# A change to a kernel

A Trainium2 kernel in Tile. Each change is traced through the code before it is run; then its result is given, and at the end why.

## The inputs

From the reference program:

~~~python
D_MODEL = 1024
BATCH = 1
SEQ = 256
DEPTH = 2
GRID_W = 64
CTX_LEN = 256
HEAD_DIM = 64
EPS = 1e-6
ROPE_BASE = 10000.0
ROPE_PAIRS = HEAD_DIM // 4
Q_BLOCK = 128
DA_HEADS = 4
DA_QK = 2 * HEAD_DIM
DA_V = 2 * HEAD_DIM
GLA_HEADS = 4
GLA_DK = 64
GLA_DV = 128
GLA_RANK = 16
GLA_TAU = 16.0
GLA_CHUNK = 64
NA_HEADS = 8
NA_DIM = 64
NA_KR = 8
NA_KC = 16
BR_W = 512
D_FF = 4 * D_MODEL
IN_SPLITS = (DA_HEADS * DA_QK, DA_HEADS * DA_QK, DA_HEADS * DA_V,
             GLA_HEADS * GLA_DK, GLA_HEADS * GLA_DK, GLA_HEADS * GLA_DV, GLA_HEADS * GLA_DV, 2 * GLA_RANK,
             NA_HEADS * NA_DIM, NA_HEADS * NA_DIM, NA_HEADS * NA_DIM,
             D_MODEL, D_MODEL, D_MODEL)
N_IN = sum(IN_SPLITS)
kernel_name = "hybrid_diffattn_gla_natten_prefix_block"
_drawn_inputs = setup_inputs
def setup_inputs(seed: int = 0) -> dict:
    key = jax.random.key(seed)
    ks = jax.random.split(key, 32)
    f32 = jnp.float32
    nrm = lambda k, shape, s: jax.random.normal(k, shape, f32) * s
    d = D_MODEL
    return {
        'x': nrm(ks[0], (BATCH, SEQ, d), 1.0),
        'c': nrm(ks[1], (BATCH, d), 1.0),
        'ctx': nrm(ks[2], (BATCH, CTX_LEN, d), 1.0),
        'c_ctx': nrm(ks[3], (d,), 1.0),
        'w_mod': nrm(ks[4], (DEPTH, d, 6 * d), 0.5 * d ** -0.5),
        'b_mod': nrm(ks[5], (DEPTH, 6 * d), 0.02),
        'norm1_g': 1.0 + nrm(ks[6], (DEPTH, d), 0.02),
        'norm2_g': 1.0 + nrm(ks[7], (DEPTH, d), 0.02),
        'w_in': nrm(ks[8], (DEPTH, d, N_IN), d ** -0.5),
        'da_qn_g': 1.0 + nrm(ks[9], (DEPTH, HEAD_DIM), 0.02),
        'da_kn_g': 1.0 + nrm(ks[10], (DEPTH, HEAD_DIM), 0.02),
        'da_lambda': nrm(ks[11], (DEPTH, 4, HEAD_DIM), 0.1),
        'da_subln_g': 1.0 + nrm(ks[12], (DEPTH, DA_V), 0.02),
        'gla_a2': nrm(ks[13], (DEPTH, 2, GLA_RANK, GLA_HEADS * GLA_DK), GLA_RANK ** -0.5),
        'gla_a_b': nrm(ks[14], (DEPTH, 2, GLA_HEADS * GLA_DK), 0.1),
        'gla_gn_g': 1.0 + nrm(ks[15], (DEPTH, GLA_DV), 0.02),
        'na_qn_g': 1.0 + nrm(ks[16], (DEPTH, NA_DIM), 0.02),
        'na_kn_g': 1.0 + nrm(ks[17], (DEPTH, NA_DIM), 0.02),
        'na_rpb': nrm(ks[18], (DEPTH, NA_HEADS, 2 * NA_KR - 1, 2 * NA_KC - 1), 0.02),
        'w_br_da': nrm(ks[19], (DEPTH, BR_W, d), BR_W ** -0.5),
        'w_br_gla': nrm(ks[20], (DEPTH, BR_W, d), BR_W ** -0.5),
        'w_br_na': nrm(ks[21], (DEPTH, BR_W, d), BR_W ** -0.5),
        'w_out': nrm(ks[22], (DEPTH, d, d), d ** -0.5),
        'w_ff1': nrm(ks[23], (DEPTH, d, D_FF), d ** -0.5),
        'w_ff2': nrm(ks[24], (DEPTH, D_FF, d), D_FF ** -0.5),
    }
def setup_inputs(seed=0):
    import zlib
    import numpy as np
    out = dict(_drawn_inputs(seed))
    spreads = {}
    factors = {'norm1_g': 7.971,
     'norm2_g': 4.484,
     'da_qn_g': 8.0,
     'da_kn_g': 8.0,
     'da_lambda': 4.294,
     'da_subln_g': 64.0,
     'gla_a_b': 7.927,
     'gla_gn_g': 8.0,
     'na_qn_g': 8.0,
     'na_kn_g': 8.0,
     'na_rpb': 64.0}
    for name, (base, spread) in spreads.items():
        noise = np.random.default_rng([zlib.crc32(name.encode()), seed]).standard_normal(out[name].shape)
        drawn = base * np.exp(spread * noise) if base else spread * noise
        out[name] = __import__('jax').numpy.asarray(drawn.astype(out[name].dtype))
    for name, factor in factors.items():
        out[name] = (out[name] * factor).astype(out[name].dtype)
    return out
~~~

## The kernel

This version passes the check below. Parts that the changes do not touch are left out, as marked.

~~~python
import math
from contextlib import ExitStack
import numpy as np
import concourse.bacc as bacc
import concourse.bass as bass
import concourse.tile as tile
from concourse import bass_utils, mybir
from concourse.masks import make_identity
F32 = mybir.dt.float32
F32R = mybir.dt.float32r
I32 = mybir.dt.int32
U8 = mybir.dt.uint8
AF = mybir.ActivationFunctionType
ALU = mybir.AluOpType
AX = mybir.AxisListType
P = 128
D = 1024
KT = D // P
T = 256
NTOK = 512
DEPTH = 2
HD = 64
NH8 = 8
FF = 4 * D
EPS = 1e-6
GRID_W = 64
NA_KC = 16
NA_KR = 8
OFF_DQ, OFF_DK, OFF_DV = 0, 512, 1024
OFF_GQ, OFF_GV, OFF_GG, OFF_GA = 1536, 2048, 2560, 3072
OFF_NQ, OFF_NK, OFF_NV = 3104, 3616, 4128
OFF_GATE = (4640, 5664, 6688)
RS = -1.0 / 8192.0
SA_BMOD, SA_N1, SA_N2, SA_W = 0, 48, 56, 64
SB_GQ, SB_GQP, SB_GK, SB_GKP = 0, 64, 128, 192
SB_LAM, SB_AB, SB_A2 = 256, 512, 1024
SB_SUB, SB_GN, SB_NQ, SB_NK, SB_W = 1536, 1537, 1538, 1539, 1540
NU, NRAW, NW = 58, 2, 3
DMA_US, DMA_LAT = 2.9, 2.2
def build(nc, tc, ctx, a):
    V, S, G, PE, SP = nc.vector, nc.scalar, nc.gpsimd, nc.tensor, nc.sync
    MULT, ADD, SUB = ALU.mult, ALU.add, ALU.subtract
    ALL = [0, 1, 2, 3]
    uid = [0]
    def nm(s):
        uid[0] += 1
        return f"{s}_{uid[0]}"
    ctx.enter_context(tc.manual_schedule())
    cpool = ctx.enter_context(tc.tile_pool(name="cpool", bufs=1))
    pool = ctx.enter_context(tc.tile_pool(name="pool", bufs=1))
    ppool = ctx.enter_context(tc.tile_pool(name="ppool", bufs=1, space=bass.MemoryType.PSUM))
    def const(name, shape, dtype=F32):
        return cpool.tile(shape, dtype, name=name, tag=name)
    def u(name, dtype=F32):
        return pool.tile([P, 512], dtype, name=nm(name), tag="u", bufs=NU)
    def small(name, shape, bufs=2):
        return pool.tile(list(shape), F32, name=nm(name), tag=f"sm_{name}", bufs=bufs)
    PS = {"g": 4, "s": 2, "t": 1, "o": 1}
    def psum(tag):
        return ppool.tile([P, 512], F32, name=nm("ps" + tag), tag=tag, bufs=PS[tag])
    def mm(out, lhsT, rhs, start, stop):
        PE.matmul(out, lhsT, rhs, start=start, stop=stop)
    def rsqrt(dst, x, tmp):
        V.tensor_scalar(dst.bitcast(I32), x.bitcast(I32), -0.5, 1597463007.0, MULT, ADD)
        for thr in (3.0, 12.0, 768.0):
            V.tensor_tensor(tmp, dst, dst, MULT)
            V.tensor_tensor(tmp, tmp, x, MULT)
            V.scalar_tensor_tensor(dst, tmp, -thr, dst, ADD, MULT)
    plan = []
    st = {"dma": 0, "split": 0, "cur": 0, "live": 0, "raw": 0, "clock": 14.0, "dma_end": 12.0}
    raws, parts, arrival = {}, {}, {}
    units = []
    def plan_w(src, width=2048):
        c = len(plan)
        plan.append((src, width))
        for i in range(width // 1024):
            units.append((c, i))
    def plan_mod(src):
        units.append((len(plan), None))
        plan.append((src, 2048))
    def refill(force=False):
        while True:
            if st["dma"] < len(plan) and st["raw"] < NRAW:
                src, w = plan[st["dma"]]
                r = pool.tile([P, w], F32, name=nm("raw"), tag="raw", bufs=NRAW)
                SP.dma_start(r, src)
                raws[st["dma"]] = r
                st["dma_end"] = max(st["dma_end"], st["clock"]) + w / 2048 * DMA_US
                arrival[st["dma"]] = st["dma_end"] + DMA_LAT
                st["dma"] += 1
                st["raw"] += 1
                continue
            if st["split"] == len(units):
                return
            c, i = units[st["split"]]
            if c not in raws or not (force or arrival[c] <= st["clock"]):
                return
            force = False
            if i is not None:
                if st["live"] == NW:
                    return
                st["live"] += 1
                s = raws[c][:, i * 1024:(i + 1) * 1024]
                h = pool.tile([P, 1024], F32R, name=nm("wh"), tag="wh", bufs=NW)
                lo = pool.tile([P, 1024], F32R, name=nm("wl"), tag="wl", bufs=NW)
                S.activation(h, s, AF.Copy)
                V.tensor_tensor(lo, s, h.bitcast(F32), SUB)
                parts[st["split"]] = (h, lo)
                if (i + 1) * 1024 == plan[c][1]:
                    del raws[c]
                    st["raw"] -= 1
            st["split"] += 1
    def take():
        n = st["cur"]
        while st["split"] <= n:
            refill(True)
        st["cur"] += 1
        assert st["split"] > n
        c, i = units[n]
        return raws[c] if i is None else parts.pop(n)
    def retire(mod=False):
        if mod:
            del raws[units[st["cur"] - 1][0]]
            st["raw"] -= 1
        else:
            st["live"] -= 1
    jobs, done, deferred = [], set(), []
    def stream():
        while True:
            if not jobs or (jobs[0][1] is not None and jobs[0][1] not in done):
                yield None
                continue
            key, _, fn = jobs.pop(0)
            for t in fn():
                st["clock"] += t
                refill()
                yield t
                for d in list(deferred):
                    d[0] -= 1
                    if d[0] <= 0:
                        deferred.remove(d)
                        d[1]()
            done.add(key)
    gemm = stream()
    def advance(us):
        while us > 0:
            t = next(gemm)
            if t is None:
                return
            us -= t
    def drain(key):
        while key not in done:
            t = next(gemm)
            assert t is not None or key in done, key
    def weave(gen):
        for us in gen:
            st["clock"] += 0.7
            advance(us)
    def rotate(gens, k, us):
        gens, live = iter(gens), []
        while True:
            while len(live) < k:
                g = next(gens, None)
                if g is None:
                    break
                live.append(g)
                if len(live) < k:
                    break
            if not live:
                return
            for g in list(live):
                if next(g, 0) == 0:
                    live.remove(g)
                yield us
    ident = const("ident", [P, P])
    make_identity(nc, ident)
    ones = const("ones", [P, P])
    V.memset(ones, 1.0)
    rope = const("rope", [P, 2, 2, HD])
    tri = const("tri", [P, 4, P])
    ind = const("ind", [P, P])
    msk = const("msk", [P, 2, 2, P], U8)
    cc = const("cc", [P, KT, 2])
    sc = const("sc", [P, KT, 32])
    sa = [const(f"sa{l}", [P, SA_W]) for l in range(DEPTH)]
    mod = [const(f"mod{l}", [P, 48, 2]) for l in range(DEPTH)]
    scl = [[const(f"scl{l}{n}", [P, KT, 2]) for n in range(2)] for l in range(DEPTH)]
    amask = [const(f"amask{i}", [P, 2, 2, P]) for i in range(2)]
    zb = [[const(f"zb{i}{j}", [P, 512]) for j in range(2)] for i in range(4)]
    def mod_load(l, b):
        ts = []
        for i in range(4):
            t = u("wm")
            SP.dma_start(t, a["w_mod"][l, b][:, i * 512:(i + 1) * 512])
            ts.append(t.rearrange("p (k n) -> p k n", k=2))
        return ts
    def mod_mm(raw):
        ps = psum("t")
        for i in range(2):
            for g in range(4):
                PE.matmul(ps[32 * g:32 * g + 32, :256], sc[:, 2 * g + i, :], raw(2 * g + i), start=i == 0, stop=i == 1,
                          tile_position=(0, 32 * g))
        ev = pool.tile([P, 256], F32, name=nm("mev"), tag="mev", bufs=3)
        S.activation(ev, ps[:, :256], AF.Copy)
        return ev
    def mod_finish(l, b, ev):
        js = [b, KT + b] if b < 8 else [2 * b, 2 * b + 1]
        ps2 = psum("t")
        for i, j in enumerate(js):
            PE.transpose(ps2[:, i * P:(i + 1) * P], ev[:, i * P:(i + 1) * P], ident)
        for i, j in enumerate(js):
            m = mod[l][:, j, :]
            V.tensor_reduce(m, ps2[:, i * P:(i + 1) * P].rearrange("p (g r) -> p r g", g=4)[:, 0:2, :], AX.X, ADD)
            V.tensor_scalar(m, m, sa[l][:, SA_BMOD + j:SA_BMOD + j + 1], None, ADD)
            for n in range(2):
                k = j - (1 if n == 0 else 4) * KT
                if 0 <= k < KT:
                    g = sa[l][:, (SA_N1 if n == 0 else SA_N2) + k:][:, 0:1]
                    V.tensor_scalar(scl[l][n][:, k, :], m, 1.0, g, ADD, MULT)
                    V.tensor_scalar(scl[l][n][:, k, :], scl[l][n][:, k, :], RS, None, MULT)
    def mod_job(l, b, loaded=None):
        if loaded is None:
            plan_mod(a["w_mod"][l, b])
        def run():
            if loaded is None:
                raw = take().rearrange("p (k n) -> p k n", k=KT)
                ev = mod_mm(lambda k: raw[:, k, :])
                retire(mod=True)
            else:
                ev = mod_mm(lambda k: loaded[b][k // 2][:, k % 2, :])
            deferred.append([4, lambda: mod_finish(l, b, ev)])
            yield 1.0
        jobs.append((("mod", l, b), None, run))
    def flush():
        while deferred:
            deferred.pop(0)[1]()
    def norm_stat(acc, k, xk, ncol):
        sq = u("sq") if k else acc
        S.activation(sq[:, :ncol], xk[:, :ncol], AF.Square)
        if k:
            V.tensor_tensor(acc[:, :ncol], acc[:, :ncol], sq[:, :ncol], ADD)
    def norm_rms(acc, ncol):
        nt = ncol // P
        ps = psum("s")
        for t in range(nt):
            mm(ps[:, t * P:(t + 1) * P], acc[:, t * P:(t + 1) * P], ones, True, True)
        ms = small("ms", [P, 4])
        V.tensor_scalar(ms[:, :nt], ps.rearrange("p (t c) -> p t c", c=P)[:, :nt, 0], 1.0 / D, EPS, MULT, ADD)
        r = small("nr", [P, 4])
        tmp = small("nt", [P, 4])
        rsqrt(r[:, :nt], ms[:, :nt], tmp[:, :nt])
        rb = u("rb").rearrange("p (t c) -> p t c", c=P)
        V.tensor_copy(rb[:, :nt], r[:, :nt].unsqueeze(2).to_broadcast([P, nt, P]))
        return rb
    def norm_bcast(rb, ncol):
        pb = psum("o")
        for t in range(ncol // P):
            mm(pb[:, t * P:(t + 1) * P], rb[:, t, :], ident, True, True)
        return pb
    def split_pair(name, ncol):
        if ncol <= 256:
            t = u(name, dtype=F32R)
            return t[:, :ncol], t[:, 256:256 + ncol]
        return u(name, dtype=F32R), u(name, dtype=F32R)
    def split(z):
        h, lo = split_pair("sp", z.shape[-1])
        S.activation(h, z, AF.Copy)
        V.tensor_tensor(lo, z, h.bitcast(F32), SUB)
        return h, lo
    def norm_apply(l, n, k, xk, pb, ncol):
        y = u("hn")
        V.tensor_tensor(y[:, :ncol], xk[:, :ncol], pb[:, :ncol], MULT)
        j = (0 if n == 0 else 3) * KT + k
        for s in range(ncol // T):
            c = slice(s * T, (s + 1) * T)
            S.activation(y[:, c], y[:, c], AF.Identity, bias=mod[l][:, j, s:s + 1], scale=scl[l][n][:, k, s:s + 1])
        return split(y[:, :ncol])
    def norm_jobs(l, n, x, acc, ncol, h, mods, ld):
        rb = []
        def rms():
            rb.append(norm_rms(acc(), ncol))
            yield 0.1
        def apply():
            pb = norm_bcast(rb[0], ncol)
            h.extend(norm_apply(l, n, k, x[k], pb, ncol) for k in range(KT))
            yield 0.1
        half = (len(mods) + 1) // 2
        jobs.append(((l, "rms", n), None, rms))
        for m in mods[:half]:
            mod_job(*m, ld)
        jobs.append(((l, "apply", n), None, apply))
        for m in mods[half:]:
            mod_job(*m, ld)
    def mod_loads(mods):
        ld = {}
        def load():
            for m in mods:
                ld[m[1]] = mod_load(*m)
            yield 0.1
        if mods:
            jobs.append((("load", mods[0]), None, load))
        return ld
    def tok_job(key, src, h, parts_, evac):
        for c in range(2):
            plan_w(src[c])
        def run():
            pss = [psum("g") for _ in parts_]
            for k in range(KT):
                if k % 2 == 0:
                    pc = take()
                wh, wl = [p[:, (k % 2) * 512:(k % 2 + 1) * 512] for p in pc]
                for i, (ps, (t, c0, c1)) in enumerate(zip(pss, parts_)):
                    hh, hl = [x[:, t * P:(t + 1) * P] for x in h[k]]
                    mm(ps[:, c0:c1], hh, wh[:, c0:c1], k == 0, False)
                    mm(ps[:, c0:c1], hh, wl[:, c0:c1], False, False)
                    mm(ps[:, c0:c1], hl, wh[:, c0:c1], False, k == KT - 1)
                    if k == KT - 1:
                        evac(i, ps)
                    if k % 2 == 1 and i == len(parts_) - 1:
                        retire()
                    yield 0.65 * (c1 - c0) / 512
        jobs.append((key, None, run))
    def chan_mm(ps, w, kk, rhs, ncol, first, last):
        wh, wl = [p[:, kk * P:(kk + 1) * P] for p in w]
        rh, rl = [x[:, :ncol] for x in rhs]
        mm(ps[:, :ncol], wh, rh, first, False)
        mm(ps[:, :ncol], wh, rl, False, False)
        mm(ps[:, :ncol], wl, rh, False, last)
        return 0.65 * ncol / 512
    def heads_rms(zs, width):
        n, g = len(zs), 512 // width
        ss = small(f"ss{n * g}", [P, n * g])
        for i, z in enumerate(zs):
            sq = u("hsq")
            S.activation(sq, z, AF.Square)
            V.tensor_reduce(ss[:, i * g:(i + 1) * g], sq.rearrange("p (g w) -> p g w", w=width), AX.X, ADD)
            yield 0.6
        V.tensor_scalar(ss, ss, 1.0 / width, EPS, MULT, ADD)
        r = small(f"sr{n * g}", [P, n * g])
        tmp = small(f"st{n * g}", [P, n * g])
        rsqrt(r, ss, tmp)
        yield 2.0
        return r.rearrange("p (n g) -> p n g", g=g)
    def scale_heads(out, z, r, width):
        g = 512 // width
        V.tensor_tensor(out.rearrange("p (g w) -> p g w", w=width), z.rearrange("p (g w) -> p g w", w=width),
                        r.unsqueeze(2).to_broadcast([P, g, width]), MULT)
    def to_y(src, t0, gain, y):
        for half in range(2):
            ps = psum("t")
            for i in range(2):
                for s in range(2):
                    c = (2 * half + i) * P
                    PE.transpose(ps[:, (2 * i + s) * P:(2 * i + s + 1) * P], src[s][:, c:c + P], ident)
            for i in range(2):
                yh, yl = [x[:, t0 * P:(t0 + 2) * P] for x in y[2 * half + i]]
                p = ps[:, i * 2 * P:(i + 1) * 2 * P]
                S.activation(yh, p, AF.Copy, scale=gain)
                V.scalar_tensor_tensor(yl, p, gain, yh.bitcast(F32), MULT, SUB)
            yield 1.2
    def transpose_probs(e, n):
        ps = psum("t")
        for i in range(n):
            PE.transpose(ps[:, i * P:(i + 1) * P], e[:, i * P:(i + 1) * P], ident)
        pt = u("pt")
        S.activation(pt[:, :n * P], ps[:, :n * P], AF.Copy)
        return pt
    def kq_heads(j, q, k, kgain, out):
        ps = psum("t")
        for t in range(4):
            PE.transpose(ps[:, t * P:(t + 1) * P], k[t][:, j * P:(j + 1) * P], ident)
        kt = u("kT")
        S.activation(kt, ps, AF.Copy, scale=kgain)
        yield 1
        nt = len(q)
        ps = psum("t")
        for t in range(nt):
            PE.transpose(ps[:, t * P:(t + 1) * P], q[t][:, j * P:(j + 1) * P], ident)
        qz = zb[j % 4]
        for i in range(2):
            V.tensor_copy(qz[i][64 * i:64 * i + 64, :nt * P], ps[64 * i:64 * i + 64, :nt * P])
        out[j] = (kt, qz)
    def heads_units(q, k, kgain, unit):
        kq = {}
        nq = len(q)
        order = [kq_heads(0, q, k, kgain, kq)]
        for j in range(4):
            if j < 3:
                order.append(kq_heads(j + 1, q, k, kgain, kq))
            for t in range(nq):
                order.append(unit(j, t, kq))
        return order
    def da_attn(L, lam_init, y):
        l, sb, q, k, v = L["l"], L["sb"], L["dq"], L["dk"], L["dv"]
        nq = len(L["qt"])
        tab = []
        for (g0, g1, f) in ((SB_GQ, SB_GQP, RS * HD ** -0.5), (SB_GK, SB_GKP, RS)):
            t = small("ropet", [P, 2, 2, HD])
            V.tensor_tensor(t[:, 0], rope[:, 0], sb[:, g0:g0 + HD].unsqueeze(1).to_broadcast([P, 2, HD]), MULT)
            V.tensor_tensor(t[:, 1], rope[:, 1], sb[:, g1:g1 + HD].unsqueeze(1).to_broadcast([P, 2, HD]), MULT)
            t2 = t.rearrange("p a t d -> p (a t d)")
            V.tensor_scalar(t2, t2, f, None, MULT)
            gc = small("gainc", [P, HD])
            V.tensor_scalar(gc, sb[:, g0:g0 + HD], f, None, MULT)
            tab.append((t, gc))
        lp = small("lp", [P, 2, HD], 1)
        sl = sb[:, SB_LAM:SB_LAM + 4 * HD].rearrange("p (a b d) -> p a b d", a=2, b=2)
        V.tensor_tensor(lp, sl[:, :, 0], sl[:, :, 1], MULT)
        ls = small("ls", [P, 2], 1)
        V.tensor_reduce(ls, lp, AX.X, ADD)
        S.activation(ls, ls, AF.Exp)
        nlam = small("nlam", [P, 1], 1)
        V.scalar_tensor_tensor(nlam, ls[:, 1:2], -lam_init, ls[:, 0:1], ADD, SUB)
        gain = small("dgain", [P, 1], 1)
        V.tensor_scalar(gain, sb[:, SB_SUB:SB_SUB + 1], 0.5 * (1.0 - lam_init) * RS, None, MULT)
        yield 1.5
        drain((l, "dk"))
        r = yield from heads_rms(q + k, HD)
        h8 = lambda x: x.rearrange("p (h d) -> p h d", d=HD)
        h5 = lambda x: x.rearrange("p (h r f i) -> p h r f i", r=2, f=2, i=16)
        for i, z in enumerate(q + k):
            t = i if i < nq else i - nq
            tb, gc = tab[0 if i < nq else 1]
            scale_heads(z, z, r[:, i], HD)
            if t < 2:
                z2 = u("rope2")
                tb4 = tb.rearrange("p a t (r f i) -> p a t r f i", r=2, f=2)
                for f in range(2):
                    V.tensor_tensor(h5(z2)[:, :, :, f], h5(z)[:, :, :, 1 - f],
                                    tb4[:, 1, t, :, f].unsqueeze(1).to_broadcast([P, NH8, 2, 16]), MULT)
                V.tensor_tensor(h8(z), h8(z), tb[:, 0, t].unsqueeze(1).to_broadcast([P, NH8, HD]), MULT)
                V.tensor_tensor(z, z, z2, ADD)
                yield 2.5
            else:
                V.tensor_tensor(h8(z), h8(z), gc.unsqueeze(1).to_broadcast([P, NH8, HD]), MULT)
                yield 1.2
        o = [u("dao") for _ in range(nq)]
        def unit(h, t, kq):
            kt, qz = kq[h]
            lat = t < 2
            nk = 512 if lat else 256
            k0 = 0 if lat else 256
            st_ = small("dst", [P, 6], 6)
            e = [u("e1"), u("e2")]
            if lat:
                for i in range(2):
                    ps = psum("s")
                    mm(ps, qz[i][:, t * P:(t + 1) * P], kt, True, True)
                    V.tensor_reduce(st_[:, i:i + 1], ps, AX.X, ALU.max, negate=True)
                    S.activation(e[i], ps, AF.Exp, bias=st_[:, i:i + 1], scale=1.0, accum_out=st_[:, 2 + i:3 + i])
                    if i == 0:
                        yield 1
            else:
# ... lines 454 to 480 left out
    def na_attn(L, y):
        l, sb, q, k, v = L["l"], L["sb"], L["nq"], L["nk"], L["nv"]
        nq = len(L["qt"])
        drain((l, "nk"))
        kg = small("nag", [P, 1], 1)
# ... lines 486 to 494 left out
        def bias(j):
            tbs[j] = []
            for i in range(2):
                b = u("tb")[:, :384]
                G.dma_start(b, a["natb"][l, 2 * j + i])
                tbs[j].append(b)
# ... lines 501 to 563 left out
    def gla(L, y):
# ... lines 565 to 581 left out
        drain((l, "gv"))
        hrd = lambda x: x.rearrange("p (h r d) -> p h r d", h=4, r=2)
        bc = lambda x: x.rearrange("p (h d) -> p h d", h=4).unsqueeze(2).to_broadcast([P, 4, 2, HD])
        state = [u("S"), None, None, u("S")]
        G.memset(state[0][0:64, :], 0.0)
# ... lines 587 to 709 left out
    def start(l, h, mods):
        need_ctx = l < DEPTH - 1
        ncol = NTOK if need_ctx else T
        qt = ALL if need_ctx else [0, 1]
        full = lambda ts: [(t, 0, 512) for t in ts]
        wt = lambda g: [a["w_tok"][l, g, c] for c in range(2)]
        L = dict(l=l, h=h, ncol=ncol, qt=qt, need_ctx=need_ctx, m=[None] * KT, mh=[None] * KT)
        def load_sb():
            L["sb"] = pool.tile([P, SB_W], F32, name=nm("sb"), tag="sb", bufs=1)
            G.dma_start(L["sb"], a["sb"][l])
            yield 0.0
        jobs.append(((l, "sb"), None, load_sb))
        def copy_to(lst, cols=None):
            def f(i, ps):
                z = u("z")
                c0, c1 = cols[i][1:] if cols else (0, 512)
                S.activation(z[:, c0:c1], ps[:, c0:c1], AF.Copy)
                lst.append(z)
            return f
        def group(name, g, ts):
            L[name] = []
            tok_job((l, name), wt(g), h, full(ts), copy_to(L[name]))
        def mod_next():
            if mods:
                mod_job(*mods.pop(0))
        p = [(t, 0, 512) if t in qt else (t, 256, 512) for t in ALL]
        L["qk"] = []
        tok_job((l, "qk"), wt(3), h, p, copy_to(L["qk"], p))
        plan_w(a["w_ga"][l], 1024)
        def ga():
            w = take()
            ps = psum("g")
            for k in range(KT):
                yield chan_mm(ps, w, k, h[k], NTOK, k == 0, k == KT - 1)
            retire()
            L["gat"] = u("gat")
            S.activation(L["gat"], ps, AF.Copy)
        jobs.append(((l, "ga"), None, ga))
        L["sg"] = []
        def gate_evac(i, ps):
            t1 = u("sgt")
            S.activation(t1, ps, AF.Tanh, scale=0.5)
            z = u("sg")
            V.scalar_tensor_tensor(z, t1, 1.0, ps, ADD, MULT)
            L["sg"].append(z)
        group("gv", 4, ALL)
        tok_job((l, "gg"), wt(5), h, full(qt), gate_evac)
        for name, g, ts in (("dq", 0, qt), ("dk", 1, ALL), ("dv", 2, ALL)):
            group(name, g, ts)
            mod_next()
        def merge(bi, gi, name):
            m, mh = L["m"], L["mh"]
            def pair(j0):
                plan_w(a["w_gate"][l, gi, j0 // 2])
                plan_w(a["w_br"][l, gi, j0 // 2], 1024)
                def run():
                    y = L[name]
                    pg = []
                    t1 = []
                    for jj in range(2):
                        w = take()
                        ps = psum("g")
                        for k in range(KT):
                            yield chan_mm(ps, w, k, h[k], ncol, k == 0, k == KT - 1)
                        t = u("gt")
                        S.activation(t[:, :ncol], ps[:, :ncol], AF.Tanh, scale=0.5)
                        t1.append(t)
                        retire()
                    w = take()
                    for jj in range(2):
                        j = j0 + jj
                        pb = psum("g")
                        for k in range(4):
                            yield chan_mm(pb, w, jj * 4 + k, y[k], ncol, k == 0, k == 3)
                        t = t1[jj][:, :ncol]
                        if bi == 0:
                            m[j] = u("m")
                            V.scalar_tensor_tensor(m[j][:, :ncol], t, 1.0, pb[:, :ncol], ADD, MULT)
                        else:
                            V.scalar_tensor_tensor(t, t, 1.0, pb[:, :ncol], ADD, MULT)
                            V.tensor_tensor(m[j][:, :ncol], m[j][:, :ncol], t, ADD)
                        if bi == 2:
                            mh[j] = split(m[j][:, :ncol])
                    retire()
                return run
            for j0 in range(0, KT, 2):
                jobs.append(((l, "merge", bi, j0), (l, name), pair(j0)))
                mod_next()
        merge(0, 1, "y_gla")
        for name, g, ts in (("nq", 6, qt), ("nk", 7, ALL), ("nv", 8, ALL)):
            group(name, g, ts)
            mod_next()
        merge(1, 0, "y_da")
        merge(2, 2, "y_na")
        while mods:
            mod_next()
        return L
    def branches(L):
        l, ncol = L["l"], L["ncol"]
        lam_init = 0.8 - 0.6 * math.exp(-0.3 * l)
        new_y = lambda: [split_pair("y", ncol) for _ in range(4)]
        for name, f in (("y_gla", lambda y: gla(L, y)), ("y_da", lambda y: da_attn(L, lam_init, y)),
                        ("y_na", lambda y: na_attn(L, y))):
            L[name] = new_y()
            weave(f(L[name]))
            done.add((l, name))
    def finish(L, x, mods, tr):
        l, ncol, mh = L["l"], L["ncol"], L["mh"]
        last = l == DEPTH - 1
        NQ = 1 if last else 4
        MT = FF // P // NQ
        res, h2 = {}, []
        def mod_next():
            if mods:
                mod_job(*mods.pop(0))
        def residual(ps, k, j):
            for s in range(ncol // T):
                c = slice(s * T, (s + 1) * T)
                V.scalar_tensor_tensor(x[k][:, c], ps[:, c], mod[l][:, j, s:s + 1], x[k][:, c], MULT, ADD)
        for j in range(KT):
            if j % 2 == 0:
                plan_w(a["w_out"][l, j // 2])
            if j == 4:
                ld = mod_loads(tr)
            def out(j=j):
                if j == 0:
                    if l == 0:
                        x.extend(load_x(G))
                    res["acc"] = u("acc")
                w = take()
                ps = psum("g")
                for k in range(KT):
                    yield chan_mm(ps, w, k, mh[k], ncol, k == 0, k == KT - 1)
                retire()
                residual(ps, j, 2 * KT + j)
                norm_stat(res["acc"], j, x[j], ncol)
            jobs.append(((l, "out", j), None, out))
        norm_jobs(l, 1, x, lambda: res["acc"], ncol, h2, tr, ld)
        res["act"] = {}
        for qq in range(NQ):
            for m2 in range(MT // 2):
                gm = qq * MT + 2 * m2
                plan_w(a["w_ff1"][l, gm // 2])
                def ff1(gm=gm):
                    pss = [psum("g") for _ in range(2)]
                    first = gm == 0
                    if first:
                        w = [take(), take()]
                        for k in range(KT):
                            for i in range(2):
                                yield chan_mm(pss[i], w[i], k, h2[k], ncol, k == 0, k == KT - 1)
                    for i in range(2):
                        ps = pss[i]
                        if not first:
                            w = take()
                            for k in range(KT):
                                yield chan_mm(ps, w, k, h2[k], ncol, k == 0, k == KT - 1)
                        r1 = u("r1")
                        S.activation(r1[:, :ncol], ps[:, :ncol], AF.Relu)
                        V.tensor_tensor(r1[:, :ncol], r1[:, :ncol], r1[:, :ncol], MULT)
                        res["act"][gm + i] = split(r1[:, :ncol])
                        retire()
                jobs.append(((l, "ff1", gm), None, ff1))
                mod_next()
            for j0 in range(0, KT, 2):
                nq2 = 4 // NQ
                for q2 in range(nq2):
                    plan_w(a["w_ff2"][l, qq if NQ == 4 else q2, j0 // 2])
                def ff2(qq=qq, j0=j0, nq2=nq2):
                    pss = [psum("g"), psum("g")]
                    for q2 in range(nq2):
                        for i in range(2):
                            w = take()
                            for k in range(8):
                                yield chan_mm(pss[i], w, k, res["act"][(qq + q2) * 8 + k], ncol,
                                              q2 == 0 and k == 0, q2 == nq2 - 1 and k == 7)
                            retire()
                            if q2 < nq2 - 1:
                                continue
                            residual(pss[i], j0 + i, 5 * KT + j0 + i)
                            if qq == NQ - 1:
                                if last:
                                    SP.dma_start(a["out"][j0 + i], x[j0 + i][:, :T])
                                else:
                                    if j0 + i == 0:
                                        res["acc2"] = u("acc")
                                    norm_stat(res["acc2"], j0 + i, x[j0 + i], NTOK)
                jobs.append(((l, "ff2", qq, j0), None, ff2))
                if qq < NQ - 1:
                    mod_next()
        return res
    def load_x(eng):
        x = []
        for k in range(KT):
            t = u("x")
            eng.dma_start(t, a["xc"][k])
            x.append(t)
        return x
    S.dma_start(cc, a["cc"])
    x0 = load_x(S)
    for l in range(DEPTH):
        G.dma_start(sa[l], a["sa"][l])
    h, h1, x = [], [], []
    L0 = start(0, h, [(0, b) for b in range(8, 24)])
    res = finish(L0, x, [(1, b) for b in range(8)] + [(1, b) for b in range(18, 24)], [(1, b) for b in range(8, 13)])
    ld1 = mod_loads([(1, b) for b in range(13, 18)])
    norm_jobs(1, 0, x, lambda: res["acc2"], NTOK, h1, [(1, b) for b in range(13, 18)], ld1)
    L1 = start(1, h1, [])
    finish(L1, x, [], [])
    ld = {b: mod_load(0, b) for b in range(2)}
    refill()
    ld.update({b: mod_load(0, b) for b in range(2, 8)})
    V.memset(sc, 0.0)
    th = const("silu_t", [P, KT, 2])
    S.activation(th, cc, AF.Tanh, scale=0.5)
    V.tensor_scalar(th, th, 0.5, 0.5, MULT, ADD)
    V.tensor_tensor(sc[:, :, 0:2], th, cc, MULT)
    acc = u("acc")
    for k in range(KT):
        norm_stat(acc, k, x0[k], NTOK)
    evs = {}
    def mod_start(b):
        evs[b] = mod_mm(lambda k: ld[b][k // 2][:, k % 2, :])
    rb = norm_rms(acc, NTOK)
    mod_start(0)
    mod_start(1)
    pb = norm_bcast(rb, NTOK)
    mod_finish(0, 0, evs[0])
    next(gemm)
    for k in range(KT):
        if k + 2 < KT:
            mod_start(k + 2)
        if k + 1 < KT:
            mod_finish(0, k + 1, evs[k + 1])
        h.append(norm_apply(0, 0, k, x0[k], pb, NTOK))
        for _ in range(4):
            next(gemm)
    for dst, n in ((tri, "tri"), (ind, "ind"), (rope, "rope")):
        G.dma_start(dst, a[n])
    mskf = u("mskf")
    G.dma_start(mskf, a["msk"])
    V.tensor_copy(msk.rearrange("p h r c -> p (h r c)"), mskf)
    for t in amask:
        G.memset(t, 0.0)
    for pair_ in zb:
        for i in range(2):
            G.memset(pair_[i][64 * (1 - i):64 * (2 - i), :], 0.0)
    branches(L0)
    branches(L1)
    drain((1, "ff2", 0, 6))
def _consts():
    pos = np.arange(T)
    row = (pos // GRID_W).astype(np.float32)
    col = (pos % GRID_W).astype(np.float32)
    fr = (np.float32(10000.0) ** (-np.arange(16, dtype=np.float32) / np.float32(16))).astype(np.float32)
    ar, ac = row[:, None] * fr, col[:, None] * fr
    ca = np.concatenate([np.cos(ar), np.cos(ar), np.cos(ac), np.cos(ac)], 1)
    cb = np.concatenate([-np.sin(ar), np.sin(ar), -np.sin(ac), np.sin(ac)], 1)
    rope = np.stack([ca, cb]).astype(np.float32).reshape(2, 2, P, HD).transpose(2, 0, 1, 3)
    s, t = np.arange(P)[:, None], np.arange(P)[None, :]
    same = (s // 64) == (t // 64)
    tri = np.stack([same & (s <= t), same & (s >= t), same & (s > t), same & (s < t)], 1).astype(np.float32) / 16.0
    ind = np.where(same, np.float32(1.0 / 16), np.float32(0.0))
    m2 = np.stack([same & (s <= t), same & (s >= t)], 1).astype(np.float32)
    msk = np.broadcast_to(m2[:, None], (P, 2, 2, P)).reshape(P, 512).copy()
    return dict(rope=np.ascontiguousarray(rope), tri=np.ascontiguousarray(tri), ind=ind, msk=msk)
def _layout(i):
    c = np.ascontiguousarray
    o = {}
    xT, cT = i["x"][0].T, i["ctx"][0].T
    o["xc"] = c(np.concatenate([xT, cT], 1).reshape(KT, P, NTOK))
    o["cc"] = c(np.stack([i["c"][0], i["c_ctx"]], 1).reshape(KT, P, 2).transpose(1, 0, 2))
    wm = i["w_mod"].reshape(DEPTH, KT, P, 48, P).transpose(0, 3, 2, 1, 4)
    w1 = np.stack([wm[:, 0:8], wm[:, 8:16]], 4)
    w2 = np.stack([wm[:, 16::2], wm[:, 17::2]], 4)
    o["w_mod"] = c(np.concatenate([w1, w2], 1)).reshape(DEPTH, 24, P, KT * 2 * P)
    w_in = i["w_in"]
    def tok(off):
        w = w_in[:, :, off:off + 512].reshape(DEPTH, 2, 4, P, 512)
        return w.transpose(0, 1, 3, 2, 4).reshape(DEPTH, 2, P, 2048)
    o["w_tok"] = c(np.stack([tok(x) for x in (OFF_DQ, OFF_DK, OFF_DV, OFF_GQ, OFF_GV, OFF_GG, OFF_NQ, OFF_NK, OFF_NV)], 1))
    ga = w_in[:, :, OFF_GA:OFF_GA + 32].reshape(DEPTH, KT, P, 32).transpose(0, 2, 1, 3)
    o["w_ga"] = c(np.concatenate([ga] * 4, 3)).reshape(DEPTH, P, KT * P)
    g = np.stack([w_in[:, :, x:x + D] for x in OFF_GATE], 1).reshape(DEPTH, 3, KT, P, 4, 2, P)
    o["w_gate"] = c(g.transpose(0, 1, 4, 3, 5, 2, 6)).reshape(DEPTH, 3, 4, P, 2048)
    br = np.stack([i["w_br_da"], i["w_br_gla"], i["w_br_na"]], 1).reshape(DEPTH, 3, 4, P, 4, 2, P)
    o["w_br"] = c(br.transpose(0, 1, 4, 3, 5, 2, 6)).reshape(DEPTH, 3, 4, P, 1024)
    wo = i["w_out"].reshape(DEPTH, KT, P, 4, 2, P)
    o["w_out"] = c(wo.transpose(0, 3, 2, 4, 1, 5)).reshape(DEPTH, 4, P, 2048)
    f1 = i["w_ff1"].reshape(DEPTH, KT, P, 16, 2, P)
    o["w_ff1"] = c(f1.transpose(0, 3, 2, 4, 1, 5)).reshape(DEPTH, 16, P, 2048)
    f2 = i["w_ff2"].reshape(DEPTH, 4, 8, P, 4, 2, P)
    o["w_ff2"] = c(f2.transpose(0, 1, 4, 3, 5, 2, 6)).reshape(DEPTH, 4, 4, P, 2048)
    sa = np.zeros((DEPTH, P, SA_W), np.float32)
    sa[:, :, SA_BMOD:SA_BMOD + 48] = i["b_mod"].reshape(DEPTH, 48, P).transpose(0, 2, 1)
    sa[:, :, SA_N1:SA_N1 + KT] = i["norm1_g"].reshape(DEPTH, KT, P).transpose(0, 2, 1)
    sa[:, :, SA_N2:SA_N2 + KT] = i["norm2_g"].reshape(DEPTH, KT, P).transpose(0, 2, 1)
    o["sa"] = sa
    sb = np.zeros((DEPTH, P, SB_W), np.float32)
    perm = np.arange(HD).reshape(2, 2, 16)[:, ::-1].reshape(HD)
    sb[:, :, SB_GQ:SB_GQ + HD] = i["da_qn_g"][:, None, :]
    sb[:, :, SB_GQP:SB_GQP + HD] = i["da_qn_g"][:, None, perm]
    sb[:, :, SB_GK:SB_GK + HD] = i["da_kn_g"][:, None, :]
    sb[:, :, SB_GKP:SB_GKP + HD] = i["da_kn_g"][:, None, perm]
    sb[:, :, SB_LAM:SB_LAM + 256] = i["da_lambda"].reshape(DEPTH, 1, 256)
    ab = i["gla_a_b"].reshape(DEPTH, 2, 4, HD).transpose(0, 2, 1, 3)
    sb[:, :, SB_AB:SB_AB + 512] = ab.reshape(DEPTH, 1, 512)
    a2 = np.zeros((DEPTH, 2, 16, 4, 2, HD), np.float32)
    src = i["gla_a2"].reshape(DEPTH, 2, 16, 4, HD)
    for r in range(2):
        a2[:, r, :, :, r, :] = src[:, r]
    sb[:, 0:32, SB_A2:SB_A2 + 512] = a2.reshape(DEPTH, 32, 512)
    sb[:, :, SB_SUB] = i["da_subln_g"]
    sb[:, :, SB_GN] = i["gla_gn_g"]
    sb[:, :, SB_NQ] = np.concatenate([i["na_qn_g"]] * 2, 1)
    sb[:, :, SB_NK] = np.concatenate([i["na_kn_g"]] * 2, 1)
    o["sb"] = sb
    p = np.arange(P)
    r2, cq = p // GRID_W, p % GRID_W
    dd, mk = np.arange(6), np.arange(GRID_W)
    rr = dd[None, :] - 2 - r2[:, None] + NA_KR - 1
    c0 = np.clip(cq - NA_KC // 2, 0, GRID_W - NA_KC)
    inw = (mk[None, :] >= c0[:, None]) & (mk[None, :] < c0[:, None] + NA_KC)
    rc = np.clip(mk[None, :] - cq[:, None] + NA_KC - 1, 0, 2 * NA_KC - 2)
    tb = i["na_rpb"][:, :, rr[:, :, None], rc[:, None, :]]
    tb = np.where(inw[None, None, :, None, :], tb, np.float32(-1e30))
    o["natb"] = c(tb.reshape(DEPTH, NH8, P, 384).astype(np.float32, copy=False))
    return o
def kernel(**inputs):
    arrs = _layout({k: np.asarray(v) for k, v in inputs.items()})
    arrs.update(_consts())
    nc = bacc.Bacc("TRN2", target_bir_lowering=False, num_devices=1)
    a = {}
    for n, v in arrs.items():
        a[n] = nc.dram_tensor(n, v.shape, mybir.dt.from_np(v.dtype), kind="ExternalInput").ap()
    a["out"] = nc.dram_tensor("out", (KT, P, T), F32, kind="ExternalOutput").ap()
    with tile.TileContext(nc) as tc, ExitStack() as ctx:
        build(nc, tc, ctx, a)
    nc.finalize()
    r = bass_utils.run_bass_kernel_spmd(nc, [arrs], core_ids=[0])
    out = r.results[0]["out"]
    return np.ascontiguousarray(out.reshape(D, T).T)[None]
~~~

## The check

Each version is built for the chip and then run in the instruction-level simulator with its race detector on. The run must end, and the outputs must be finite and agree with the reference within bounds. A version can fail by a data race, a semaphore race, a deadlock, NaN or inf, wrong values, a read of memory that it has not written, or a refusal by the build. The simulator fills memory that was never written with NaN and refuses most reads of bytes that still belong to an earlier tile. Tile gives a tile its slot at its first write; tiles of one tag take their slots in the order in which the code first writes them, while other ready work may be reordered; a deadlock over slots is found when the kernel is built.

## Change 1, to the kernel above

~~~diff
--- before.py
+++ after.py
@@ -284,13 +284,10 @@
             pb = norm_bcast(rb[0], ncol)
             h.extend(norm_apply(l, n, k, x[k], pb, ncol) for k in range(KT))
             yield 0.1
-        half = (len(mods) + 1) // 2
         jobs.append(((l, "rms", n), None, rms))
-        for m in mods[:half]:
+        for m in mods:
             mod_job(*m, ld)
         jobs.append(((l, "apply", n), None, apply))
-        for m in mods[half:]:
-            mod_job(*m, ld)
     def mod_loads(mods):
         ld = {}
         def load():
@@ -911,11 +908,11 @@
         G.dma_start(sa[l], a["sa"][l])
     h, h1, x = [], [], []
     L0 = start(0, h, [(0, b) for b in range(8, 24)])
-    res = finish(L0, x, [(1, b) for b in range(8)] + [(1, b) for b in range(18, 24)], [(1, b) for b in range(8, 13)])
-    ld1 = mod_loads([(1, b) for b in range(13, 18)])
-    norm_jobs(1, 0, x, lambda: res["acc2"], NTOK, h1, [(1, b) for b in range(13, 18)], ld1)
+    res = finish(L0, x, [(1, b) for b in range(14)], [(1, b) for b in range(14, 17)])
+    t1 = [(1, b) for b in range(17, 20)]
+    norm_jobs(1, 0, x, lambda: res["acc2"], NTOK, h1, t1, mod_loads(t1))
     L1 = start(1, h1, [])
-    finish(L1, x, [], [])
+    finish(L1, x, [], [(1, b) for b in range(20, 24)])
     ld = {b: mod_load(0, b) for b in range(2)}
     refill()
     ld.update({b: mod_load(0, b) for b in range(2, 8)})
@@ -935,15 +932,19 @@
     mod_start(1)
     pb = norm_bcast(rb, NTOK)
     mod_finish(0, 0, evs[0])
+    mod_start(2)
+    mod_finish(0, 1, evs[1])
+    h.append(norm_apply(0, 0, 0, x0[0], pb, NTOK))
     next(gemm)
     for k in range(KT):
-        if k + 2 < KT:
-            mod_start(k + 2)
         if k + 1 < KT:
-            mod_finish(0, k + 1, evs[k + 1])
-        h.append(norm_apply(0, 0, k, x0[k], pb, NTOK))
+            h.append(norm_apply(0, 0, k + 1, x0[k + 1], pb, NTOK))
         for _ in range(4):
             next(gemm)
+        if k + 3 < KT:
+            mod_start(k + 3)
+        if k + 2 < KT:
+            mod_finish(0, k + 2, evs[k + 2])
     for dst, n in ((tri, "tri"), (ind, "ind"), (rope, "rope")):
         G.dma_start(dst, a[n])
     mskf = u("mskf")
~~~

### Trace

1. The diff, hunk by hunk.
- Hunk 1: `norm_jobs` queues all preloaded `mod_job`s between "rms" and "apply". Touches the `deferred` countdown, `mod[l]`, `scl[l][n]`, PSUM tags "t" and "o".
- Hunk 2: layer-1 blocks are redistributed. Blocks 0..13 are streamed in `finish(L0)`, 14..16 preloaded at layer-0 norm2, 17..19 at layer-1 norm1, 20..23 at layer-1 norm2. Touches `mod[1]`, `scl[1][1]`, tag "u" ("wm" tiles), tag "raw", and the plan order.
- Hunk 3: the prologue is re-pipelined. Touches tag "mev" (`bufs=3`), PSUM "t" (1 buf), "o", "g", the list `h`, `mod[0]`, `scl[0][0]`.

2. Which block writes which column. `js = [b, KT + b] if b < 8 else [2 * b, 2 * b + 1]`. Blocks 0..7 give j 0..15 (norm1 shift and scale), 8..11 give 16..23 (attention gate), 12..15 give 24..31 (norm2 shift), 16..19 give 32..39 (norm2 scale, since `k = j - 4*KT`), and 20..23 give 40..47 (FF gate, read as `5 * KT + j0 + i`). After the change, 0..13, 14..16, 17..19 and 20..23 still cover all 24 blocks once each.

3. When a deferred finish is emitted. `run` does `deferred.append([4, ...])` and then `yield 1.0`. The stream decrements every entry after each yield, the job's own included. A block therefore finishes after the fourth yield counted from its own. `apply` emits all its code before its single `yield 0.1`. `flush` has no call in the printed lines.

4. Does an "apply" now read a block that is still pending?
- Layer-0 norm2 reads `mod[0][:, 24+k]` and `scl[0][1]`. These come from blocks (0,8..23), streamed in `start(0)`: 3 after dq/dk/dv, 4 in merge 0, 3 after nq/nk/nv, 4 in merge 1, 2 in merge 2, 16 in all. The last is followed by merge and out jobs with dozens of yields. The pending blocks at this apply are (1,14..16), which layer 0 does not read.
- Layer-1 norm1 reads blocks (1,0..7). The pending ones are 17..19, which write `scl[1][1]` k=2..7. Their first reader is layer-1 norm2, a whole layer of yields later.
- Layer-1 norm2 reads blocks 12..19, all finished by then. The pending ones are 20..23, which this apply does not read.
All three applies read only finished columns.

5. Streamed blocks in `finish(L0)`. With NQ=4 and MT=8, each qq has 4 ff1 `mod_next` calls and 4 ff2 calls (for qq<3). The list still holds 14 entries, so qq0 takes blocks 0..7 and qq1 takes 8..13. The count and positions of `plan_mod` units are unchanged, so `take()` stays aligned with the plan. Blocks 0..7 are finished long before layer-1 norm1.

6. The late blocks 20..23. The jobs run rms, mod20, mod21, mod22, mod23, apply, ff1.
- After mod20's yield the counter is 3; after mod21, 2; after mod22, 1; after mod23, 0, so `mod_finish(1,20)` is emitted before apply.
- Block 21 finishes after apply's yield, and blocks 22 and 23 after the first two ff1 yields.
- The reader is `residual(pss[i], j0 + i, 5 * KT + j0 + i)` in ff2. With NQ=1 it follows all 16 ff1 jobs.
For j 40..47, `k = j - 32` is 8..15 and `k = j - 8` is 32 or more, so neither passes `0 <= k < KT` and no `scl` write occurs. Writers precede readers.

7. Can four blocks in a row deadlock on "mev" (3 slots)? mod23's `mod_mm` takes the fourth `ev` while ev20 is unread, because `mod_finish(1,20)` is emitted only after mod23's yield (step 6). The sequence is:
- `ps = psum("t")` for block 23 is written by PE.
- `S.activation(ev, ps[:, :256], AF.Copy)` writes ev23. It needs a "mev" slot, and all three hold ev20, ev21 and ev22.
- ev20 is released only after `PE.transpose(ps2[...], ev[...], ident)` in `mod_finish(1,20)`.
- That transpose writes `ps2 = psum("t")`, a later tile of tag "t", with `"t": 1`.
- Tiles of one tag are first written in code order, so ps23 gets the slot before ps2. The slot is released only after the copy into ev23 has read ps23.
The cycle is: ev23 waits for ev20's release, which waits for ps2's slot, which waits for ps23's release, which waits for the write of ev23. ev21 and ev22 are released by even later "t" tiles, so no other slot frees.

8. Can anything break the cycle of step 7?
- A yield between the jobs would advance the countdown. Each mod job yields exactly once, and `for m in mods: mod_job(*m, ld)` queues the four back to back.
- Recount with `stream`: the decrement loop runs on resumption after `yield t`, before the next job is popped. After mod20, 4→3; after mod21, 3→2; after mod22, 2→1. mod23's `run` then begins with ev20 at count 1, so it is unread.
- Outside code between `next(gemm)` calls: these jobs follow the (1,"merge",2) jobs gated on `(l, "y_na")`, which is marked done at the end of `branches(L1)`. They therefore run inside the final `drain`, where no other code interleaves.
- Reordering other ready work does not help, because the order within tag "t" and within tag "mev" is fixed.

9. Why did the old code escape this? With 5 mods, `half` = 3: three blocks, apply (one yield), then two blocks. The first block's counter went 3, 2, 1, then 0 after apply's yield. Its finish was emitted before the fourth `mod_mm`, so at most 3 `ev` tiles were live. The removed split supplied that extra yield. The new lists of three (14..16, 17..19) fit the three slots, provided earlier streamed blocks have finished, which the many ff2 or out yields before them ensure. Only the list of four, `range(20, 24)`, exceeds `bufs=3`.

10. The prologue, briefly.
- "mev": ev0 and ev1 are taken, finish 0 runs, ev2 is taken, finish 1 runs. At k=0, start 3 then finish 2; at k=4, start 7 then finish 6; at k=5, finish 7. At most 2 are unread at once.
- `norm_apply(k+1)` needs block k+1. Block 1 finishes before the loop, and block k+2 finishes at the end of trip k, before trip k+1 uses it. Trip 6 applies k=7, finished in trip 5.
- `h` indexing: the first `next(gemm)` yields from `load_sb`. Trip k's four calls run tok_job step k over four parts, reading `h[k]`, which is already appended. That makes 33 calls, as before.
- `pb` in "o" is held until apply 7, and no other "o" tile is taken in the printed prologue.

11. Tag "u". The new preload at layer-1 norm2 adds 16 "wm" tiles at `j == 4`. Layer 1 uses ncol=256, where each split pair takes one tile: x 8, mh 8, acc 1, wm 16, plus temporaries, well under 58. Layer 0 drops from 20 preloaded tiles to 12. The bodies of gla, na_attn and parts of da_attn are left out, and the finding does not depend on them.

12. Weighing. Data ordering of every `mod` and `scl` read closes in steps 4 to 6 and step 10. The slot cycle between "mev" (`bufs=3`) and PSUM "t" (1 buf) at block (1,23) follows from code order alone and holds on every schedule. The forecast is a deadlock over slots, found when the kernel is built, before any value is computed.

Verdict before the run: it deadlocks (chance of passing: 4 in 100).

### Result

The version deadlocked.

~~~text
DeadlockException: Deadlock detected!
Tile raw_2370_12268 (needed by I-12269, InstDMACopy from kernel.py::86) is waiting for a slot of tag 'raw' of pool 'pool' (bufs=2); all of that tag's slots are held by raw_2313_11956, raw_2322_12024.
Tile pst_2339_12118 (needed by I-12119, InstMatmult from kernel.py::210) is waiting for a slot of tag 't' of pool 'ppool' (bufs=1); all of that tag's slots are held by pst_2337_12107.
Tile mev_2338_12116 (needed by I-12117, InstActivation from kernel.py::204) is waiting for a slot of tag 'mev' of pool 'pool' (bufs=3); all of that tag's slots are held by mev_2332_12083, mev_2334_12094, mev_2336_12105.
If the tiles on a line above must be live at the same time, raise bufs= for their tag or give some of them another tag.
  line 1047, in kernel: with tile.TileContext(nc) as tc, ExitStack() as ctx:
~~~

## Trying a fix

Step 7 found it: `mev_2338` is block 23's copy, `mev_2332`, `mev_2334` and `mev_2336` are blocks 20 to 22, and `pst_2339` waits behind `pst_2337`. `raw_2370` probably waits downstream. A finish must precede the fourth copy; a countdown of 3 supplies that without more space.

~~~diff
--- before.py
+++ after.py
@@ -229,5 +229,5 @@
             else:
                 ev = mod_mm(lambda k: loaded[b][k // 2][:, k % 2, :])
-            deferred.append([4, lambda: mod_finish(l, b, ev)])
+            deferred.append([3, lambda: mod_finish(l, b, ev)])
             yield 1.0
         jobs.append((("mod", l, b), None, run))
~~~

Block 20 now counts 2, 1, 0 after the yields of blocks 20, 21 and 22, so its transposes precede block 23's matmuls in tag "t" and free a "mev" slot: at most three are unread. Every deferred finish moves one yield earlier, which only brings writers further ahead of their readers. No tile is added. The remaining risk is a fault hidden behind this one, such as the 16 late "wm" tiles or the new prologue. Chance of passing: 88 in 100.

The patched version passed the check.

The run confirms that emitting block 20's finish before block 23's copy ends the deadlock, and that neither the late "wm" tiles nor the new prologue hid a failure. The patched version was not run on a chip. The patch cures the fault and keeps the whole change; each deferred finish gives up one yield of distance from its matmuls. A fourth "mev" buffer, 1 KiB per partition, is another place to mend, untested here.

## Why change 1 failed

A countdown that falls by one per yield, over jobs that yield once each, leaves as many copies unread as its starting value, so, while tag "t" has one slot, a back-to-back run at least that long needs as many "mev" slots. The rule comes from `stream` and `mod_job`. Before the change, the yield of "apply" between the third and fourth blocks kept the count within three.

On a chip. The build stops while the instructions are being ordered, so no program exists and nothing reaches a chip.

The trace in hindsight. Steps 7 and 8 decided it and hold: the slot cycle and the recounted countdown. Step 9 named what had protected the old code. Step 4 is wrong to count block 20 among the blocks pending at layer-1 norm2: as step 6 counts, its finish is emitted before that apply, so only 21 to 23 are pending, and the ordering it concludes still holds. Step 11 gave only a partial count of tag "u", with bodies left out; the message names no "u" tile, and the patched version passed in the simulator. That pass also supports steps 5 and 10, whose code the patch keeps. It emits deferred finishes one yield earlier, so it does not test the exact countdown timing in steps 4 and 6. The trace forecast no second fault, and the run showed none.

To carry over. When jobs whose tile is freed by a deferred step are requeued back to back, count the yields until the first release against the tag's `bufs`. Then check whether the releasing instruction needs a tag whose slots are all held until the waiting job moves on.
